# A change to a kernel

A Trainium2 kernel in raw Bass. Each change is traced through the code before it is run; then its result is given, and at the end why.

## The inputs

From the reference program:

~~~python
D_MODEL = 1024
BATCH = 1
SEQ = 512
DEPTH = 2
DEC_BATCH = 8
DEC_SEQ = 1
PAST_LEN = 4096
PAGE_SIZE = 128
N_EVEN = (DEPTH + 1) // 2
N_ODD = DEPTH // 2
CHUNK = 64
CONV_W = 4
EPS = 1e-6
DN_HEADS = 4
DN_DK = 128
DN_DV = 128
DN_QK = DN_HEADS * DN_DK
DN_V = DN_HEADS * DN_DV
DN_CONV_DIM = 2 * DN_QK + DN_V
SSM_HEADS = 8
SSM_P = 64
SSM_INNER = SSM_HEADS * SSM_P
SSM_GROUPS = 2
SSM_N = 128
SSM_CONV_DIM = SSM_INNER + 2 * SSM_GROUPS * SSM_N
MIX_EVEN = DN_V + SSM_INNER
IN_EVEN = DN_CONV_DIM + 2 * DN_HEADS + DN_V + SSM_INNER + SSM_CONV_DIM + SSM_HEADS
GLA_HEADS = 4
GLA_DK = 128
GLA_DV = 256
GLA_K = GLA_HEADS * GLA_DK
GLA_V = GLA_HEADS * GLA_DV
GLA_LR = 16
GLA_NORMALIZER = 16.0
IN_ODD = 2 * GLA_K + 2 * GLA_V + GLA_LR
PEER_HEADS = 8
PEER_DQ = 256
PEER_NKEYS = 128
PEER_TOPK = 16
PEER_N = PEER_NKEYS * PEER_NKEYS
PEER_BLOCK = 256
kernel_name = "hybrid_gdn_ssd_gla_peer_step"
~~~

The reference program's inputs, by name, type and shape:

~~~text
x_prompt: float32 [1, 512, 1024]
x_sample: float32 [8, 1, 1024]
state_dn_conv: float32 [1, 8, 3, 1536]
state_dn: float32 [1, 8, 4, 128, 128]
state_ssm_conv: float32 [1, 8, 3, 1024]
state_ssm: float32 [1, 8, 8, 64, 128]
state_gla: float32 [1, 8, 4, 128, 256]
ln_mix: float32 [2, 1024]
ln_ffn: float32 [2, 1024]
ln_final: float32 [1024]
w_in_even: float32 [1, 1024, 3600]
w_out_even: float32 [1, 1024, 1024]
dn_conv_w: float32 [1, 4, 1536]
dn_a_log: float32 [1, 4]
dn_dt_bias: float32 [1, 4]
dn_norm_w: float32 [1, 128]
ssm_conv_w: float32 [1, 4, 1024]
ssm_conv_b: float32 [1, 1024]
ssm_a_log: float32 [1, 8]
ssm_dt_bias: float32 [1, 8]
ssm_d: float32 [1, 8]
ssm_norm_w: float32 [1, 512]
w_in_odd: float32 [1, 1024, 3088]
gla_w_gate2: float32 [1, 16, 512]
gla_b_gate: float32 [1, 512]
gla_norm_w: float32 [1, 256]
w_out_odd: float32 [1, 1024, 1024]
peer_w_q: float32 [2, 1024, 2048]
peer_keys1: float32 [2, 8, 128, 128]
peer_keys2: float32 [2, 8, 128, 128]
peer_u: float32 [2, 16384, 1024]
peer_v: float32 [2, 16384, 1024]
~~~

## The kernel

This version passes the check below. Parts that the changes do not touch are left out, as marked.

~~~python
import concourse.bass as bass
from concourse import mybir
from contextlib import ExitStack
P = 128
D = 1024
KD = D // P
NP_TOK = 512
NS_TOK = 8
T = NP_TOK + NS_TOK
TH = T // 2
GROUPS = NP_TOK // P
EPS = 1e-6
NKEY = 128
TOPK = 16
PH = 8
TILE = 104
# ... lines 17 to 22 stand in the diff
WSLOTS = 4
GEMMS = [("even_in", 28), ("even_out", 8), ("query0", 16), ("odd_in", 24), ("odd_out", 8), ("query1", 16)]
BLOCKS = dict(GEMMS)
BASE = {name: sum(b for _, b in GEMMS[:k]) for k, (name, _) in enumerate(GEMMS)}
NBLOCKS = sum(BLOCKS.values())
# ... lines 28 to 35 left out
def build_program(nc, io):
# ... lines 37 to 40 left out
    X = mybir.AxisListType.X
    ds = bass.ds
    with ExitStack() as ctx:
# ... lines 44 to 46 left out
        def sem(name):
            if name not in sems:
                sems[name] = ctx.enter_context(nc.semaphore(name))
            return sems[name]
        xT = sb("xT", [P, KD, T])
        h_at = nc.sbuf_base
        hT = sb("hT", [P, KD, T])
# ... lines 54 to 68 left out
        arena = sb("arena", [P, ARENA])
        assert nc.sbuf_base == arena_at + 4 * ARENA
        ps = ctx.enter_context(nc.psum_tensor("ps", [P, 8, 512], f32))
        ident = masks[:, IDENT, :]
# ... lines 73 to 83 left out
            def take(self, *shape, dt=f32):
                n = 1
                for x in shape:
                    n *= x
                words = n // 2 if dt == f16 else n
                v = arena[:, self.at:self.at + words]
                self.at += words
                assert self.at <= self.end, (self.at, self.end)
                if dt != f32:
                    v = v.bitcast(dt)
                if len(shape) == 2:
                    v = v.rearrange("p (a b) -> p a b", a=shape[0])
                if len(shape) == 3:
                    v = v.rearrange("p (a b c) -> p a b c", a=shape[0], b=shape[1])
                return v
# ... lines 99 to 170 left out
        ulo = Region(pr.at).take_r("u_lo", 2, JG * KD, P)
        uring = pr.take(2, JG * KD, P)
# ... lines 173 to 176 left out
        stage = [pr.take(NKEY, TILE) for _ in range(2)]
        h0 = pr.at
        hot_i = pr.take(3, GT, NKEY)
        hot_j = pr.take(3, GT, NKEY)
# ... lines 181 to 184 left out
        ex = Region(r0 + NKEY * TILE, h0)
        hhi = ex.take_r("h_hi", KD, T)
        uhi = ex.take_r("u_hi", 2, JG * KD, P)
        vlo = Region(ex.at).take_r("v_lo", 2, JG, D)
        vring = ex.take(2, JG, D)
        ex = Region(r0, r0 + NKEY * TILE)
        vhi = ex.take_r("v_hi", 2, JG, D)
        gring = ex.take(2, NT * JG, TILE).rearrange("p s (n j) t -> p s n j t", j=JG)
        ex = Region(h0)
        alo = Region(ex.at).take_r("a_lo", 2, JG, T)
        hlo = at_byte("h_lo", h_at, KD, T)
        aring = ex.take(2, JG, T)
        ahi = ex.take_r("a_hi", 2, JG, T)
        tk = Region(r0)
        query = tk.take(2 * PH, T)
        score = tk.take(2 * PH, NKEY)
        cand = tk.take(PH, TOPK * TOPK)
        eq = tk.take(PH * TOPK, TOPK)
        topv = tk.take(2 * PH, TOPK)
        topi = tk.take(2 * PH, TOPK, dt=u32)
        topf = tk.take(2 * PH, TOPK)
        keys = tk.take(2 * PH, NKEY)
        bests = tk.take(PH, TOPK)
# ... lines 208 to 214 stand in the diff
        @block.sync
        def _(sp):
            n = 0
            for dst, src in ((masks[:, :, :], io["masks"]), (xT[:, :, :], io["xT"]), (ln[:, :, :], io["ln"]),
                             (conv_w[:, :, :], io["conv_w"]), (conv_b[:, :], io["conv_b"]),
                             (small_w[:, :, :], io["small_w"]), (glr_w[:, :, :], io["glr_w"]),
                             (head_w[:, :], io["head_w"]), (gate2[:, :], io["gate2"]),
                             (small_b[:, :], io["small_b"].to_broadcast([P, 16])),
                             (a_log[:, :], io["a_log"].to_broadcast([P, 12]))):
                sp.dma_start(dst, src).then_inc(sem("params"), 16)
                n += 1
            assert n == NLOADS
            def load_block(i, u, base):
                sp.dma_start(wring[:, u, :, :].rearrange("p k c -> p (k c)"),
                             io["weights"][ds(WSLOTS * i + (base + u), 1)].rearrange("a p c -> (a p) c"))\
                    .then_inc(sem(f"w_loaded{u}"), 16)
            def stream(name):
                base = BASE[name]
                if base == 0:
                    for u in range(WSLOTS):
                        load_block(0, u, 0)
                with sp.Fori(int(base == 0), BLOCKS[name] // WSLOTS) as i:
                    for u in range(WSLOTS):
# ... lines 238 to 247 stand in the diff
                def store_gates(n, slot):
                    sp.wait_ge(sem("gate_free"), n * GS + (L * NT * GS + GS + 3))
                    sp.dma_start(io["gates"][:, ds(n, 1)].rearrange("p a j t -> p (a j t)"),
                                 stage[slot].rearrange("p j t -> p (j t)")).then_inc(sem(f"stored{slot}"), 16)
# ... lines 252 to 277 stand in the diff
            experts(0)
            stream("odd_in")
            stream("odd_out")
# ... lines 281 to 283 left out
        def _(pool):
            pool.iota(iota[:, :], pattern=[[1, NKEY]], base=0, channel_multiplier=0,
                      allow_small_or_imprecise_dtypes=True).then_inc(sem("iota_ready"), 1)
            pool.dma_start(buf_c, io["conv_buf"]).then_inc(sem("buf_loaded"), 16)
            pool.wait_ge(sem("conv_done"), 21)
            pool.dma_start(io["o_conv_s"], new_c).then_inc(sem("stored"), 16)
            pool.dma_start(io["o_conv_p"], tail_c).then_inc(sem("stored"), 16)
            with pool.Fori(0, GROUPS) as g:
# ... lines 292 to 296 left out
            pool.dma_start(io["o_dn"][:, 0, :], s_dn.rearrange("p h d -> p (h d)")).then_inc(sem("stored"), 16)
            pool.dma_start(io["o_ssm"][:, 0, :], s_ssm).then_inc(sem("stored"), 16)
            pool.dma_start(sm_dn.rearrange("p a d -> p (a d)"), io["s_dn"]).then_inc(sem("even_states"), 16)
            pool.dma_start(sm_ssm.rearrange("p a d -> p (a d)"), io["s_ssm"]).then_inc(sem("even_states"), 16)
            pool.wait_ge(sem("even_sample"), 1)
            pool.dma_start(io["o_dn"][:, 1:9, :], sm_dn.rearrange("p (b h) d -> p b (h d)", b=NS_TOK))\
                .then_inc(sem("even_stored"), 16)
            pool.dma_start(io["o_ssm"][:, 1:9, :], sm_ssm).then_inc(sem("even_stored"), 16)
# ... lines 305 to 310 stand in the diff
                    pool.tensor_tensor(hot, hot, gT[:, ds(n * GT, GT)].rearrange("p (t a) -> p t a", a=1)
                                       .to_broadcast([P, GT, NKEY]), ALU.mult).then_inc(sem("hot_j_ready"), 1)
                with pool.Fori(0, NT) as n:
                    with pool.Fori(0, GS // GTURN) as i:
# ... lines 315 to 325 stand in the diff
            pool.dma_start(sm_gla.rearrange("p a d -> p (a d)"), io["s_gla"]).then_inc(sem("odd_states"), 16)
            pool.wait_ge(sem("odd_group"), GROUPS + 1)
            pool.dma_start(io["o_gla"][:, 0, :], s_gla.rearrange("p h d -> p (h d)")).then_inc(sem("odd_stored"), 16)
            pool.wait_ge(sem("odd_sample"), 1)
            pool.dma_start(io["o_gla"][:, 1:9, :], sm_gla.rearrange("p (b h) d -> p b (h d)", b=NS_TOK))\
# ... lines 331 to 333 left out
            pool.dma_start(io["o_y"], hT[:, :, :]).then_inc(sem("stored"), 16)
# ... lines 335 to 338 left out
        def _(pe):
            def mm(out, lhsT, rhs, start=True, stop=True):
                return pe.matmul(out, lhsT, rhs, start=start, stop=stop)
            def norm(k):
                pe.wait_ge(sem("squares_ready"), k + 1)
                for h in range(2):
                    for c in range(KD):
                        last = mm(ps[:, h, 0:TH], ones, nsq[:, c, h * TH:(h + 1) * TH], c == 0, c == KD - 1)
                last.then_inc(sem("ssq_ready"), 1)
            def gemm(name):
                base = BASE[name]
                with pe.Fori(0, BLOCKS[name] // WSLOTS) as i:
                    for u in range(WSLOTS):
                        pe.wait_ge(sem(f"w_loaded{u}"), i * 16 + 16 * (base // WSLOTS + 1))
                        pe.wait_ge(sem("gemm_free"), WSLOTS * i + (base + u + 1))
# ... lines 354 to 358 left out
            def root_sums(count, nblocks, per):
                pe.wait_ge(sem("sq4_ready"), count)
# ... lines 361 to 371 left out
            pe.wait_ge(sem("gemm_free"), BASE["even_out"] + 2)
# ... lines 373 to 461 left out
            for b in range(NS_TOK):
                for h in range(4):
                    last = mm(ps[:, b, h * P:(h + 1) * P], sm_r[:, h, b:b + 1].to_broadcast([P, P]), ident)
# ... lines 465 to 472 left out
            for b in range(NS_TOK):
                for k in range(4):
                    last = mm(ps[:, b, k * P:(k + 1) * P], sm_xd[:, k, b:b + 1].to_broadcast([P, P]), ident)
# ... lines 476 to 483 left out
            root_sums(4, 4, 2)
            pe.wait_ge(sem("mix_ready"), 1)
            gemm("even_out")
# ... lines 487 to 506 stand in the diff
                pe.wait_ge(sem("hot_j_ready"), k)
                pe.wait_ge(sem("gate_free"), k)
                for t in range(GT):
# ... lines 510 to 512 left out
            def experts(L):
                with pe.Fori(0, NT) as n:
                    with pe.Fori(0, GS // GTURN) as i:
# ... lines 516 to 518 left out
                def product(bank, w, w_hi, x, x_hi, first, final):
                    for h in range(2):
                        cols = slice(h * TH, (h + 1) * TH)
                        mm(ps[:, bank + h, 0:TH], w_hi, x[:, cols], first, False)
                        mm(ps[:, bank + h, 0:TH], w_hi, x_hi[:, cols], False, False)
                    for h in range(2):
                        cols = slice(h * TH, (h + 1) * TH)
# ... lines 526 to 565 stand in the diff
            pe.wait_ge(sem("h_ready"), 3)
            gemm("odd_in")
            pe.wait_ge(sem("gemm_free"), BASE["odd_out"] + 2)
            for h in range(2):
                for c in range(KD):
                    last = mm(ps[0:16, h, 0:TH], glr_w[:, c, :], hT[:, c, h * TH:(h + 1) * TH], c == 0, c == KD - 1)
# ... lines 572 to 579 left out
            with pe.Fori(0, GROUPS) as g:
# ... lines 581 to 586 left out
                for b in range(8):
                    last = pe.transpose(ps[:, 2 + b // 4, (b % 4) * P:(b % 4 + 1) * P], o_sl[:, 8 + b, :], ident)
# ... lines 589 to 592 left out
                for h in range(4):
                    last = pe.transpose(ps[:, 4, h * P:(h + 1) * P], kc[:, h, :], ident)
# ... lines 595 to 636 left out
        def _(act):
            def f(out, in_, func, **k):
                return act.activation(out, in_, func, **k)
# ... lines 640 to 645 left out
            def copies(name, dst):
                base = BASE[name]
                with act.Fori(0, BLOCKS[name] // WSLOTS) as i:
                    for u in range(WSLOTS):
                        act.wait_ge(sem("gemm_done"), WSLOTS * i + (base + u + 1))
                        f(dst[:, ds(WSLOTS * i + u, 1), :].rearrange("p a (b t) -> p (a b) t", b=2),
                          both(2 * (u % 2)), ACT.Copy).then_inc(sem("gemm_free"), 1)
# ... lines 653 to 658 stand in the diff
            norm(0)
            copies("even_in", proj)
            act.wait_ge(sem("gates_abs"), 1)
            f(g_abs, g_abs, ACT.Exp, scale=-1.0).then_inc(sem("act_gates"), 1)
            act.wait_ge(sem("act_gates"), 1)
            f(g_abs, g_abs, ACT.Ln, bias=eps[:, 2:3]).then_inc(sem("act_gates"), 1)
            f(neg_a, a_log[:, :], ACT.Exp).then_inc(sem("act_gates"), 1)
# ... lines 666 to 670 left out
            for r in range(2):
# ... lines 672 to 675 left out
                f(sq4.rearrange("p a (b t) -> p (a b) t", b=2), ps[:, :, 0:TH], ACT.Sqrt,
                  scale=(float(P), 1.0)[r], bias=eps[:, 1 - r:2 - r]).then_inc(sem("roots4_ready"), 1)
            with act.Fori(0, GROUPS) as g:
# ... lines 679 to 681 left out
                f(w_sl, conv[:, :, ds(g * P, P)], ACT.Copy).then_inc(sem("w_cut"), 1)
                at("dec_ready")
                f(dec, dec, ACT.Exp).then_inc(sem("dec_exp"), 1)
                f(egc, gct, ACT.Exp)
                f(erow, ps[:, 0:3, :].rearrange("p b (h i) -> p (b h) i", h=4), ACT.Exp).then_inc(sem("erow_ready"), 1)
                for l in range(1, LEVELS):
                    at("vt_mm", LEVELS - 1, l)
                    f(vt, bank4(6), ACT.Copy).then_inc(sem("vt_ready"), 1)
                at("wt_mm")
                f(wt, bank4(5), ACT.Copy, scale=-1.0).then_inc(sem("wt_ready"), 1)
                at("vn_mm")
                f(vn, bank4(6), ACT.Copy).then_inc(sem("vn_ready"), 1)
            act.wait_ge(sem("even_group"), GROUPS + 1)
            f(sm_val[0:NS_TOK, 0:12], g12[0:NS_TOK, 4, :], ACT.Exp).then_inc(sem("sm_exp"), 1)
            act.wait_ge(sem("even_sample"), 1)
            f(sq4, hT[:, 0:4, :], ACT.Square).then_inc(sem("sq4_ready"), 1)
            act.wait_ge(sem("sums4_ready"), 3)
            f(sq4.rearrange("p a (b t) -> p (a b) t", b=2), ps[:, :, 0:TH], ACT.Sqrt,
              scale=1.0 / P, bias=eps[:, 0:1]).then_inc(sem("roots4_ready"), 1)
            act.wait_ge(sem("ssm_gated"), 1)
            f(sq4, hT[:, 4:8, :], ACT.Square).then_inc(sem("sq4_ready"), 1)
            act.wait_ge(sem("sums4_ready"), 4)
            f(sq4[:, 0:2, :].rearrange("p a (b t) -> p (a b) t", b=2), ps[:, 0:4, 0:TH], ACT.Sqrt,
              scale=1.0 / 256, bias=eps[:, 0:1]).then_inc(sem("roots4_ready"), 1)
# ... lines 706 to 720 stand in the diff
                      ps[:, 2 * pair(s):2 * pair(s) + 2, :].rearrange("p b (t j) -> p j b t", j=NKEY), ACT.Copy)\
                        .then_inc(sem("gate_free"), 1)
                def tile(n, slot, stored):
                    act.wait_ge(sem(f"stored{slot}"), stored)
                    with act.Fori(0, GS // GTURN) as i:
                        for s in range(GTURN):
                            step(n, slot, GTURN * i + s, s)
                    step(n, slot, GS - 1, GTURN)
                with act.Fori(0, NT // 2) as i:
                    tile(2 * i, 0, 16 * i + 16 * (L * (NT // 2 + 1) + 1))
# ... lines 731 to 753 stand in the diff
                cut_u(0, 0)
                cut_u(1, 0)
                gelu(0, 0)
# ... lines 757 to 768 stand in the diff
            norm(2)
            copies("odd_in", oproj)
            act.wait_ge(sem("glr_mm"), 1)
            f(split(glrT[0:16]), both(0, 16), ACT.Copy).then_inc(sem("glr_ready"), 1)
            act.wait_ge(sem("gk_abs"), 1)
            f(gk2, gk2, ACT.Exp, scale=-1.0).then_inc(sem("act_gk"), 1)
            f(sm_a2, sm_a2, ACT.Exp, scale=-1.0).then_inc(sem("act_gk"), 1)
# ... lines 776 to 779 left out
            f(sm_a, sm_a, ACT.Exp, scale=1.0 / 16).then_inc(sem("sm_alpha"), 1)
            f(oproj[:, 16:24, :], oproj[:, 16:24, :], ACT.Silu).then_inc(sem("gates_silu"), 1)
            with act.Fori(0, GROUPS) as g:
# ... lines 783 to 785 left out
                f(gk_sl, gk[:, ds(g, 1), :].rearrange("p a b -> p (a b)"), ACT.Copy)
                f(o_sl, oproj[:, 0:16, ds(g * P, P)], ACT.Copy).then_inc(sem("odd_cut"), 1)
                at("v_mm")
                f(vtok, ps[:, 2:4, :].rearrange("p b (v i) -> p (b v) i", v=4), ACT.Copy).then_inc(sem("vtok_ready"), 1)
                at("dm_ready")
                f(e_q, dm, ACT.Exp)
                f(e_k, dm, ACT.Exp, scale=-1.0)
                f(e_b, bt, ACT.Exp)
                f(dl, dl, ACT.Exp).then_inc(sem("exps_ready"), 1)
            act.wait_ge(sem("odd_sample"), 1)
            f(o_sq, hT[:, :, :], ACT.Square).then_inc(sem("sq4_ready"), 1)
            act.wait_ge(sem("sums4_ready"), 5)
            f(o_r.rearrange("p a (b t) -> p (a b) t", b=2), ps[:, :, 0:TH], ACT.Sqrt,
# ... lines 799 to 803 left out
        def _(dve):
            tt, stt, tsc, cp = dve.tensor_tensor, dve.scalar_tensor_tensor, dve.tensor_scalar, dve.tensor_copy
            SUB, ADD, MUL = ALU.subtract, ALU.add, ALU.mult
            def signal(name):
                dve.drain()
                dve.sem_inc(sem(name), 1)
# ... lines 810 to 816 left out
            def residual(name):
                base = BASE[name]
                with dve.Fori(0, BLOCKS[name] // WSLOTS) as i:
                    for u in range(WSLOTS):
                        dve.wait_ge(sem("gemm_done"), WSLOTS * i + (base + u + 1))
                        x = xT[:, ds(WSLOTS * i + u, 1), :].rearrange("p a (b t) -> p (a b) t", b=2)
                        tt(x, both(2 * (u % 2)), x, ADD).then_inc(sem("gemm_free"), 1)
# ... lines 824 to 830 left out
            with dve.Fori(0, 20) as n:
                dve.wait_ge(sem("gemm_free"), n + 3)
# ... lines 833 to 842 left out
                dve.sem_inc(sem("conv_done"), 1)
# ... lines 844 to 885 left out
            with dve.Fori(0, GROUPS) as g:
# ... lines 887 to 916 left out
                tt(pmat, mask4(IDENT), pmat, SUB).then_inc(sem("p0_ready"), 1)
# ... lines 918 to 955 left out
                dve.sem_inc(sem("even_group"), 1)
# ... lines 957 to 1018 left out
            def top16(L, n, src, vals, idx, count):
                for k in range(count):
                    dve.max(vals(k)[:, 0:8], src(k))
                dve.drain()
                for k in range(count):
                    dve.max_index(idx(k)[:, 0:8], vals(k)[:, 0:8], src(k))
                dve.drain()
                for k in range(count):
                    dve.match_replace(out=src(k), in_to_replace=vals(k)[:, 0:8], in_values=src(k), imm_value=-3e38)
                dve.drain()
                for k in range(count):
                    dve.max(vals(k)[:, 8:16], src(k))
                dve.drain()
                for k in range(count):
                    dve.max_index(idx(k)[:, 8:16], vals(k)[:, 8:16], src(k))
                dve.drain()
            def peer(L):
                norm(2 * L + 1)
                R = slice(0, TILE)
                dve.wait_ge(sem("iota_ready"), 1)
                dve.wait_ge(sem("keys_loaded"), 16 * (L + 1))
                signal("topk_free")
                with dve.Fori(0, NT) as n:
                    dve.wait_ge(sem("score_ready"), n + (L * NT + 1))
                    cp(iota16, iota[:, 0:TOPK])
                    top16(L, n, lambda k: score[R, k, :], lambda k: topv[R, k, :], lambda k: topi[R, k, :], 2 * PH)
                    dve.sem_inc(sem("topk_free"), 1)
                    cp(topf[R], topi[R])
                    for h in range(PH):
                        tt(cand[R, h, :].rearrange("p (a b) -> p a b", a=TOPK),
                           topv[R, 2 * h, :].rearrange("p (a b) -> p a b", b=1).to_broadcast([TILE, TOPK, TOPK]),
# ... lines 1050 to 1064 stand in the diff
                        cp(posf[R], posu[R])
                        dve.drain()
                        tt(eq[R], posf[R].rearrange("p h (k a) -> p (h k) a", a=1).to_broadcast([TILE, PH * TOPK, TOPK]),
                           iota16[R].rearrange("p (k a) -> p k a", k=1).to_broadcast([TILE, PH * TOPK, TOPK]), ALU.is_equal)
                        dve.drain()
                        for h in range(PH):
                            e = eq[R, h * TOPK:(h + 1) * TOPK, :]
                            tt(e, e, topf[R, 2 * h + side:2 * h + side + 1, :].to_broadcast([TILE, TOPK, TOPK]), MUL)
# ... lines 1073 to 1078 stand in the diff
                    cp(idx1T[:, cols], ps[:, 4, 0:TILE])
                    cp(idx2T[:, cols], ps[:, 4, TILE:2 * TILE])
                    cp(gT[:, cols], ps[:, 4, 2 * TILE:3 * TILE])
                    dve.drain()
                def step(n, s):
                    dve.wait_ge(sem("gate_mm"), n + (L * NT * GS + 1))
                    at = ds(n * GT, GT)
                    def hot(idx):
                        return (iota[:, :].rearrange("p (a i) -> p a i", a=1).to_broadcast([P, GT, NKEY]),
                                idx[:, at].rearrange("p (t a) -> p t a", a=1).to_broadcast([P, GT, NKEY]), ALU.is_equal)
                    tt(hot_j[:, hot_slot(s)], *hot(idx2T)).then_inc(sem("hot_eq_ready"), 1)
                    tt(hot_i[:, hot_slot(s)], *hot(idx1T)).then_inc(sem("hot_i_ready"), 1)
                with dve.Fori(0, NT) as n:
                    with dve.Fori(0, GS // GTURN) as i:
# ... lines 1093 to 1102 stand in the diff
                    dve.wait_ge(sem("ahi_ready"), m * (2 * JG) + (slot * JG + L * NKEY + j + 1))
                    tt(alo[:, slot, j, :], aring[:, slot, j, :], ahi[:, slot, j, :].bitcast(f32), SUB).then_inc(sem("act_ready"), 1)
# ... lines 1105 to 1118 stand in the diff
                        if nxt is not None and c < JG:
                            rest_a(nxt, nxt_m, c)
                        if new_m is not None and JG <= c < JG + UCUT:
                            rest_u(slot, new_m, c - JG)
                    dve.drain()
                dve.wait_ge(sem("hhi_ready"), L + 1)
                tt(hlo[:, :, :], hT[:, :, :], hhi[:, :, :].bitcast(f32), SUB).then_inc(sem("h_split"), 1)
                for slot in range(2):
                    for k in range(UCUT):
                        rest_u(slot, 0, k)
# ... lines 1129 to 1138 stand in the diff
            peer(0)
            norm(2)
            dve.wait_ge(sem("odd_loads"), 16)
            dve.wait_ge(sem("gk_sample_mm"), 1)
            tt(gk, ps[:, 4:8, :], gbias.rearrange("p (a c) -> p a c", a=1).to_broadcast([P, GROUPS, 512]), ADD)
            tt(sm_a, ps[:, 2, 0:32].rearrange("p (h b) -> p h b", h=4),
               head_w[:, 11:15].rearrange("p (h b) -> p h b", b=1).to_broadcast([P, 4, NS_TOK]), ADD)
# ... lines 1146 to 1152 left out
            tt(sm_a, sm_a, sm_a2, SUB).then_inc(sem("sm_gk"), 1)
            tt(gk, gk, gk2, SUB)
# ... lines 1155 to 1158 left out
            dve.sem_inc(sem("s_ready"), 1)
# ... lines 1160 to 1162 left out
            with dve.Fori(0, GROUPS) as g:
# ... lines 1164 to 1170 left out
                tt(chunks(dl), b16[:, :, GC - 1:GC].to_broadcast([P, 16, GC]), b16, SUB).then_inc(sem("dm_ready"), 1)
# ... lines 1172 to 1193 left out
                dve.sem_inc(sem("odd_group"), 1)
# ... lines 1195 to 1210 left out
            dve.sem_inc(sem("gla_states_new"), 1)
# ... lines 1212 to 1226 left out
INPUTS = dict(
# ... lines 1228 to 1232 left out
OUTPUTS = dict(
# ... lines 1234 to 1243 left out
    return np.ascontiguousarray(np.stack(m, axis=1).astype(np.float32))
def kernel(**inp):
# ... lines 1246 to 1248 left out
    A = {k: np.asarray(v) for k, v in inp.items()}
# ... lines 1250 to 1254 left out
    def cols(v):
        return v.reshape(-1, P).T
    we, wo = A["w_in_even"][0], A["w_in_odd"][0]
    qkv, a_in, b_in, gate, z, xbc, dt_in = np.split(we, [1536, 1540, 1544, 2056, 2568, 3592], axis=1)
# ... lines 1259 to 1261 left out
    keys = [np.stack([A["peer_keys1"][l], A["peer_keys2"][l]], axis=1).reshape(16, NKEY, P).transpose(2, 0, 1)
            for l in range(2)]
    conv_buf = np.concatenate([A["state_dn_conv"][0], A["state_ssm_conv"][0]], axis=2)
    ins = dict(
# ... lines 1266 to 1271 left out
        small_w=rows(np.concatenate([a_in, dt_in, b_in], axis=1)),
        glr_w=rows(glr),
        head_w=np.concatenate([cols(A["dn_norm_w"][0]), cols(A["ssm_norm_w"][0]),
                               cols(np.repeat(A["ssm_d"][0], 64)), cols(A["gla_norm_w"][0]),
                               cols(A["gla_b_gate"][0]), zero((P, 1), np.float32)], axis=1),
# ... lines 1277 to 1284 left out
        keys0=keys[0], keys1=keys[1],
        weights=np.concatenate([blocks(np.concatenate([qkv, xbc, gate, z], axis=1)), blocks(A["w_out_even"][0]),
                                blocks(A["peer_w_q"][0]), blocks(np.concatenate([qk, v_in, og], axis=1)),
                                blocks(A["w_out_odd"][0]), blocks(A["peer_w_q"][1])], axis=0),
    )
    for l in range(2):
        u = A["peer_u"][l].reshape(NKEY, NG, JG, KD, P)
        ins[f"u{l}"] = u.transpose(1, 4, 2, 3, 0).reshape(NG, P, JG * D)
        v = A["peer_v"][l].reshape(NKEY, NG, JG, D)
        ins[f"v{l}"] = v.transpose(1, 0, 2, 3).reshape(NG, P, JG * D)
# ... lines 1295 to 1297 left out
    io = {k: nc.dram_tensor("in_" + k, s, f32, kind="ExternalInput").ap() for k, s in INPUTS.items()}
    for k, s in INPUTS.items():
        assert ins[k].shape == s and ins[k].dtype == np.float32, (k, ins[k].shape, s)
    io.update({k: nc.dram_tensor("out_" + k, s, f32, kind="ExternalOutput").ap() for k, s in OUTPUTS.items()})
# ... lines 1302 to 1307 stand in the diff
    tail = r["out_o_conv_p"].transpose(1, 2, 0).reshape(1, 1, 3, 2560)
    new = r["out_o_conv_s"].transpose(3, 1, 2, 0).reshape(1, NS_TOK, 3, 2560)
    dn = r["out_o_dn"].reshape(P, 9, 4, P).transpose(1, 2, 0, 3)[None]
# ... lines 1311 to 1315 left out
~~~

## The check

Each version is built for the chip and then run in the instruction-level simulator with its race detector on. The run must end, and the outputs must be finite and agree with the reference within bounds. A version can fail by a data race, a semaphore race, a deadlock, NaN or inf, wrong values, a read of memory that it has not written, or a refusal by the build. The simulator fills memory that was never written with NaN and refuses most reads of bytes that still belong to an earlier tile.

## Change 1, to the kernel above

~~~diff
--- before.py
+++ after.py
@@ -17,6 +17,10 @@
 NT = T // TILE
 JG = 2
 NG = NKEY // JG
+AT = 4
+AG = AT * NT
+NN = NG - AG
+VSLOT = (0, 2, 1, 3)
 GT = 8
 GS = TILE // GT
 GTURN = 6
@@ -208,7 +212,11 @@
         bestj = tk.take(PH, TOPK, dt=u32)
         posu = tk.take(PH, TOPK, dt=u32)
         posf = tk.take(PH, TOPK)
+        diff = tk.take(PH, TOPK)
+        query_tile = tk.take(2 * PH, TILE)
         res = tk.take(3, P)
+        ahead = tk.take(2, JG, T)
+        assert tk.at <= h0
         ssum = tk.take(PH)
         iota16 = tk.take(TOPK)
         block = ctx.enter_context(nc.Block())
@@ -238,10 +246,12 @@
                         sp.wait_ge(sem("gemm_done"), WSLOTS * i + (base + u - WSLOTS + 1))
                         load_block(i, u, base)
             def experts(L):
-                def load(what, ring, slot, g):
+                def load(what, ring, slot, g, place=None):
                     sp.dma_start(ring[:, slot].rearrange("p a b -> p (a b)"),
                                  io[what][L][ds(g, 1)].rearrange("a p c -> (a p) c"))\
-                        .then_inc(sem(f"{what}_loaded{slot}"), 16)
+                        .then_inc(sem(f"{what}_loaded{slot if place is None else place}"), 16)
+                def load_v(place, g):
+                    load("v", vring if place < 2 else uring, place % 2, g, place)
                 def load_gates(slot, g):
                     sp.dma_start(gring[:, slot],
                                  io["gates"][:, :, ds(g * JG, JG), :]).then_inc(sem(f"g_loaded{slot}"), 16)
@@ -252,26 +262,52 @@
                 sp.wait_ge(sem("h_ready"), 2 * L + 2)
                 for slot in range(2):
                     load("u", uring, slot, slot)
+                with sp.Fori(0, AG // 2) as m:
+                    for slot in range(2):
+                        sp.wait_ge(sem("half_done"), m * (4 * JG) + (2 * JG * (slot + 1) + 2 * L * AG * JG))
+                        load("u", uring, slot, 2 * m + (slot + 2))
+                        sp.wait_ge(sem("half_free"), m * (4 * JG) + (2 * JG * (slot + 1) + 2 * L * AG * JG + 2))
+                        sp.dma_start(io["ahead"][ds(2 * m + slot, 1)].rearrange("a p c -> (a p) c"),
+                                     ahead[:, slot].rearrange("p j t -> p (j t)")).then_inc(sem(f"put{slot}"), 16)
                 with sp.Fori(0, NT // 2) as i:
                     store_gates(2 * i, 0)
                     store_gates(2 * i + 1, 1)
                 store_gates(NT - 1, 0)
                 sp.wait_ge(sem("stored1"), 16 * (NT // 2) * (L + 1) + 16)
                 for slot in range(2):
-                    load("v", vring, slot, slot)
+                    load_v(slot, AG + slot)
                 sp.wait_ge(sem("stored0"), 16 * (NT // 2 + 1) * (L + 1) + 16)
                 for slot in range(2):
-                    load_gates(slot, slot)
-                with sp.Fori(1, NG // 2) as m:
+                    load_gates(slot, AG + slot)
+                with sp.Fori(1, NN // 2) as m:
                     for slot in range(2):
-                        sp.wait_ge(sem("pre_done"), m * (2 * JG) + (JG * (slot - 1) + L * NKEY))
-                        load("u", uring, slot, 2 * m + slot)
+                        sp.wait_ge(sem("pre_done"), m * (2 * JG) + (JG * (slot - 1) + L * NN * JG))
+                        load("u", uring, slot, 2 * m + (slot + AG))
                         sp.wait_ge(sem("gated"), m * (2 * JG) + (JG * (slot - 1) + L * NKEY))
-                        load_gates(slot, 2 * m + slot)
+                        load_gates(slot, 2 * m + (slot + AG))
                         sp.wait_ge(sem("y_done"), m * (2 * KD) + (KD * (slot - 1) + L * KD * NG))
-                        load("v", vring, slot, 2 * m + slot)
+                        load_v(slot, 2 * m + (slot + AG))
+                for slot in range(2):
+                    sp.wait_ge(sem(f"put{slot}"), 16 * (AG // 2) * (L + 1) + 16)
+                def load_ahead(slot, g, vs):
+                    sp.wait_ge(sem("gated"), g * JG + (L * NKEY + (NN - 1) * JG))
+                    load_gates(slot, g)
+                    sp.wait_ge(sem("y_done"), g * KD + (L * KD * NG + (NN - 1) * KD))
+                    sp.dma_start(aring[:, slot].rearrange("p j t -> p (j t)"),
+                                 io["ahead"][ds(g, 1)].rearrange("a p c -> (a p) c"))\
+                        .then_inc(sem(f"a_loaded{slot}"), 16)
+                    for k, place in vs:
+                        load_v(place, g + k)
+                load_ahead(0, 0, ((0, VSLOT[0]), (1, VSLOT[1])))
+                load_ahead(1, 1, ((1, VSLOT[2]), (2, VSLOT[3])))
+                with sp.Fori(0, AG // 4 - 1) as m:
+                    for k in range(4):
+                        load_ahead(k % 2, 4 * m + (k + 2), ((2, VSLOT[k]),))
+                for k in range(2):
+                    load_ahead(k, AG - 2 + k, ())
             for slot in range(2):
                 sp.sem_inc(sem(f"stored{slot}"), 16)
+                sp.sem_inc(sem(f"put{slot}"), 16)
             stream("even_in")
             stream("even_out")
             stream("query0")
@@ -305,6 +341,10 @@
             def peer(L):
                 pool.wait_ge(sem("h_ready"), 2 * L + 2)
                 pool.dma_start(keys, io["keys"][L]).then_inc(sem("keys_loaded"), 16)
+                pool.wait_ge(sem("gemm_free"), BASE[f"query{L}"] + BLOCKS[f"query{L}"] + 2)
+                with pool.Fori(0, NT) as n:
+                    pool.wait_ge(sem("score_mm"), n + (L * NT + 1))
+                    pool.tensor_copy(query_tile, query[:, :, ds(n * TILE, TILE)]).then_inc(sem("query_ready"), 1)
                 def step(n, s):
                     pool.wait_ge(sem("hot_eq_ready"), n + (L * NT * GS + 1))
                     hot = hot_j[:, hot_slot(s)]
@@ -315,11 +355,18 @@
                         for s in range(GTURN):
                             step(n * GS + i * GTURN + s, s)
                     step(n * GS + (GS - 1), GTURN)
-                with pool.Fori(0, NG // 2) as m:
+                def rest_v(place, t):
+                    pool.wait_ge(sem("vhi_ready"), t + (L * NG + 1))
+                    hi, lo, full = (uhi, ulo, uring) if place >= 2 else (vhi, vlo, vring)
+                    k = place % 2
+                    pool.tensor_tensor(lo[:, k], full[:, k], hi[:, k].bitcast(f32),
+                                       ALU.subtract).then_inc(sem("v_ready"), 1)
+                with pool.Fori(0, NN // 2) as m:
                     for slot in range(2):
-                        pool.wait_ge(sem("vhi_ready"), 2 * m + (L * NG + slot + 1))
-                        pool.tensor_tensor(vlo[:, slot], vring[:, slot], vhi[:, slot].bitcast(f32),
-                                           ALU.subtract).then_inc(sem("v_ready"), 1)
+                        rest_v(slot, 2 * m + slot)
+                with pool.Fori(0, AG // 4) as m:
+                    for k in range(4):
+                        rest_v(VSLOT[k], 4 * m + (k + NN))
             peer(0)
             pool.wait_ge(sem("h_ready"), 3)
             pool.dma_start(gbias, io["gbias"].to_broadcast([P, 512])).then_inc(sem("odd_loads"), 16)
@@ -487,20 +534,35 @@
             def retrieval(L):
                 pe.wait_ge(sem("gemm_free"), BASE[f"query{L}"] + BLOCKS[f"query{L}"] + 2)
                 pe.wait_ge(sem("keys_loaded"), 16 * (L + 1))
-                for n in range(NT):
-                    pe.wait_ge(sem("score_free"), L * NT + n + 1)
+                def scores(n):
+                    pe.wait_ge(sem("query_ready"), n + (L * NT + 1))
+                    pe.wait_ge(sem("score_free"), n + (L * NT + 1))
                     for k in range(2 * PH):
                         last = mm(ps[0:TILE, k // 4, (k % 4) * P:(k % 4 + 1) * P],
-                                  query[:, k, n * TILE:(n + 1) * TILE], keys[:, k, :])
+                                  query_tile[:, k, :], keys[:, k, :])
                     last.then_inc(sem("score_mm"), 1)
-                    if n:
-                        chosen(L, n - 1)
-                chosen(L, NT - 1)
-            def chosen(L, n):
-                pe.wait_ge(sem("chosen"), L * NT + n + 1)
-                for k in range(3):
-                    last = pe.transpose(ps[:, 4, k * TILE:(k + 1) * TILE], res[0:TILE, k, :], ident[0:TILE, 0:TILE])
-                last.then_inc(sem("chosen_mm"), 1)
+                def pre_ahead(slot, m):
+                    pe.wait_ge(sem(f"u_loaded{slot}"), 16 * m + 16 * (L * NG // 2 + 1))
+                    for j in range(JG):
+                        for h in range(2):
+                            pe.wait_ge(sem("half_free"), m * (4 * JG) + (2 * JG * slot + 2 * L * AG * JG + 2 * j + h + 1))
+                            for c in range(KD):
+                                last = mm(ps[:, 5 + h, 0:TH], uring[:, slot, j * KD + c, :],
+                                          hT[:, c, h * TH:(h + 1) * TH], c == 0, c == KD - 1)
+                            last.then_inc(sem("half_done"), 1)
+                def tile(n):
+                    for k in range(AT):
+                        pre_ahead(k % 2, n * (AT // 2) + k // 2)
+                    pe.wait_ge(sem("chosen"), n + (L * NT + 1))
+                    for k in range(3):
+                        last = pe.transpose(ps[:, 4, k * TILE:(k + 1) * TILE], res[0:TILE, k, :], ident[0:TILE, 0:TILE])
+                    last.then_inc(sem("chosen_mm"), 1)
+                scores(0)
+                with pe.Fori(0, NT - 1) as n:
+                    scores(n + 1)
+                    tile(n)
+                tile(NT - 1)
+                pe.wait_ge(sem("half_free"), 2 * (L + 1) * AG * JG + 2)
             def step(n, s, L):
                 k = n + (L * NT * GS + 1)
                 pe.wait_ge(sem("hot_i_ready"), k)
@@ -526,40 +588,47 @@
                         last = mm(ps[:, bank + h, 0:TH], w, x_hi[:, cols], False, final)
                     return last
                 def pre(slot, m):
-                    pe.wait_ge(sem("u_ready"), 2 * m + (L * NG + slot + 1))
+                    pe.wait_ge(sem("u_ready"), 2 * m + (L * NN + slot + 1))
                     for j in range(JG):
-                        pe.wait_ge(sem("pre_free"), m * (2 * JG) + (slot * JG + L * NKEY + j + 1))
+                        pe.wait_ge(sem("pre_free"), m * (2 * JG) + (slot * JG + L * NN * JG + j + 1))
                         for c in range(KD):
                             last = product(2 * j, ulo[:, slot, j * KD + c, :], uhi[:, slot, j * KD + c, :],
                                            hlo[:, c, :], hhi[:, c, :], c == 0, c == KD - 1)
                         last.then_inc(sem("pre_done"), 1)
-                def out(slot, m):
-                    pe.wait_ge(sem("v_ready"), 2 * m + (L * NG + slot + 1))
-                    pe.wait_ge(sem("act_ready"), m * (2 * JG) + (slot * JG + L * NKEY + JG))
+                def out(slot, t, place):
+                    pe.wait_ge(sem("v_ready"), t + (L * NG + 1))
+                    pe.wait_ge(sem("act_ready"), t * JG + (L * NKEY + JG))
                     for c in range(KD):
-                        pe.wait_ge(sem("y_free"), m * (2 * KD) + (slot * KD + L * KD * NG + c + 1))
-                        cols = slice(c * P, (c + 1) * P)
+                        pe.wait_ge(sem("y_free"), t * KD + (L * KD * NG + c + 1))
                         for j in range(JG):
-                            last = product(4 + 2 * (c % 2), vlo[:, slot, j, cols], vhi[:, slot, j, cols],
-                                           alo[:, slot, j, :], ahi[:, slot, j, :], j == 0, j == JG - 1)
+                            if place < 2:
+                                lo, hi = (v[:, place, j, c * P:(c + 1) * P] for v in (vlo, vhi))
+                            else:
+                                lo, hi = (v[:, place - 2, j * KD + c, :] for v in (ulo, uhi))
+                            last = product(4 + 2 * (c % 2), lo, hi, alo[:, slot, j, :], ahi[:, slot, j, :],
+                                           j == 0, j == JG - 1)
                         last.then_inc(sem("y_done"), 1)
                 pe.wait_ge(sem("gate_free"), (L + 1) * NT * GS + 3)
                 pe.wait_ge(sem("h_split"), L + 1)
                 pre(0, 0)
-                with pe.Fori(0, NG // 2 - 1) as m:
+                with pe.Fori(0, NN // 2 - 1) as m:
                     pre(1, m)
-                    out(0, m)
+                    out(0, 2 * m, 0)
                     pre(0, m + 1)
-                    out(1, m)
-                pre(1, NG // 2 - 1)
-                out(0, NG // 2 - 1)
-                out(1, NG // 2 - 1)
+                    out(1, 2 * m + 1, 1)
+                pre(1, NN // 2 - 1)
+                out(0, NN - 2, 0)
+                out(1, NN - 1, 1)
+                with pe.Fori(0, AG // 4) as m:
+                    for k in range(4):
+                        out(k % 2, 4 * m + (k + NN), VSLOT[k])
             def peer(L):
                 norm(2 * L + 1)
                 pe.wait_ge(sem("h_ready"), 2 * L + 2)
                 gemm(f"query{L}")
                 retrieval(L)
                 experts(L)
+            pe.sem_inc(sem("score_mm"), 1)
             pe.sem_inc(sem("gate_mm"), 2)
             peer(0)
             norm(2)
@@ -653,6 +722,7 @@
             act.wait_ge(sem("params"), 16 * NLOADS)
             act.wait_ge(sem("eps_ready"), 1)
             act.sem_inc(sem("gemm_free"), 2)
+            act.sem_inc(sem("half_free"), 2)
             act.sem_inc(sem("gate_free"), 3)
             act.sem_inc(sem("pre_free"), 2)
             act.sem_inc(sem("score_free"), 1)
@@ -706,15 +776,35 @@
             def peer(L):
                 norm(2 * L + 1)
                 copies(f"query{L}", query)
-                with act.Fori(0, NT) as n:
-                    act.wait_ge(sem("score_mm"), n + (L * NT + 1))
-                    act.wait_ge(sem("topk_free"), n + (L * NT + 1))
+                def scores(n):
+                    act.wait_ge(sem("score_mm"), n + (L * NT + 2))
+                    act.wait_ge(sem("topk_free"), n + (L * (NT + 1) + 1))
                     f(score[0:TILE].rearrange("p (b k) i -> p b (k i)", b=4), ps[0:TILE, 0:4, :], ACT.Copy)\
                         .then_inc(sem("score_ready"), 1)
                     act.wait_ge(sem("score_ready"), n + (L * NT + 1))
                     act.sem_inc(sem("score_free"), 1)
+                def best(n):
                     act.wait_ge(sem("best_diff"), n + (L * NT + 1))
-                    f(bests[0:TILE], posf[0:TILE], ACT.Exp).then_inc(sem("best_exp"), 1)
+                    f(diff[0:TILE], diff[0:TILE], ACT.Exp).then_inc(sem("best_exp"), 1)
+                def gelu_ahead(slot, m):
+                    act.wait_ge(sem(f"put{slot}"), 16 * m + 16 * (L * AG // 2 + 1))
+                    for k in range(2 * JG):
+                        act.wait_ge(sem("half_done"), m * (4 * JG) + (2 * JG * slot + 2 * L * AG * JG + k + 1))
+                        f(ahead[:, slot, k // 2, (k % 2) * TH:(k % 2 + 1) * TH], ps[:, 5 + k % 2, 0:TH],
+                          ACT.Gelu_apprx_tanh).then_inc(sem("half_free"), 1)
+                def tile_ahead(n, more=True):
+                    for k in range(AT):
+                        gelu_ahead(k % 2, n * (AT // 2) + k // 2)
+                        if k == 1 and more:
+                            scores(n + 1)
+                        if k == 2:
+                            best(n)
+                scores(0)
+                with act.Fori(0, NT - 1) as n:
+                    tile_ahead(n)
+                tile_ahead(NT - 1, False)
+                for slot in range(2):
+                    act.wait_ge(sem(f"put{slot}"), 16 * (AG // 2) * (L + 1) + 16)
                 def step(tile, slot, k, s):
                     act.wait_ge(sem("gate_mm"), tile * GS + k + (L * NT * GS + 3))
                     f(stage[slot][:, :, ds(k * GT, GT)].rearrange("p j (b t) -> p j b t", b=2),
@@ -731,23 +821,25 @@
                     tile(2 * i + 1, 1, 16 * i + 16 * (L * (NT // 2) + 1))
                 tile(NT - 1, 0, 16 * (NT // 2) + 16 * (L * (NT // 2 + 1) + 1))
                 def cut_u(slot, m):
-                    act.wait_ge(sem(f"u_loaded{slot}"), 16 * m + 16 * (L * NG // 2 + 1))
+                    act.wait_ge(sem(f"u_loaded{slot}"), 16 * m + 16 * (L * NG // 2 + AG // 2 + 1))
                     f(uhi[:, slot], uring[:, slot], ACT.Copy).then_inc(sem("uhi_ready"), 1)
-                def cut_v(slot, m):
-                    act.wait_ge(sem(f"v_loaded{slot}"), 16 * m + 16 * (L * NG // 2 + 1))
-                    f(vhi[:, slot], vring[:, slot], ACT.Copy).then_inc(sem("vhi_ready"), 1)
+                def cut_v(place, count):
+                    before = L * (NN // 2 + AG // 4 if place < 2 else AG // 4)
+                    act.wait_ge(sem(f"v_loaded{place}"), 16 * count + 16 * (before + 1))
+                    hi, full = (uhi, uring) if place >= 2 else (vhi, vring)
+                    f(hi[:, place % 2], full[:, place % 2], ACT.Copy).then_inc(sem("vhi_ready"), 1)
                 def gelu(slot, m):
                     for j in range(JG):
-                        act.wait_ge(sem("pre_done"), m * (2 * JG) + (slot * JG + L * NKEY + j + 1))
+                        act.wait_ge(sem("pre_done"), m * (2 * JG) + (slot * JG + L * NN * JG + j + 1))
                         f(split(aring[:, slot, j, :]), both(2 * j), ACT.Gelu_apprx_tanh).then_inc(sem("pre_free"), 1)
-                def cut_a(slot, m):
+                def cut_a(slot, t):
                     for j in range(JG):
-                        act.wait_ge(sem("gated"), m * (2 * JG) + (slot * JG + L * NKEY + j + 1))
+                        act.wait_ge(sem("gated"), t * JG + (L * NKEY + j + 1))
                         f(ahi[:, slot, j, :], aring[:, slot, j, :], ACT.Copy).then_inc(sem("ahi_ready"), 1)
                 def group(slot, m):
                     act.wait_ge(sem("y_free"), m * (2 * KD) + (slot * KD + (L * NG - 1) * KD + 2))
                     gelu(slot, m)
-                    cut_a(slot, m)
+                    cut_a(slot, 2 * m + slot)
                     cut_v(slot, m)
                 act.wait_ge(sem("stored1"), 16 * (NT // 2) * (L + 1) + 16)
                 f(hhi[:, :, :], hT[:, :, :], ACT.Copy).then_inc(sem("hhi_ready"), 1)
@@ -757,12 +849,24 @@
                 act.wait_ge(sem("stored0"), 16 * (NT // 2 + 1) * (L + 1) + 16)
                 cut_a(0, 0)
                 cut_v(0, 0)
-                with act.Fori(0, NG // 2 - 1) as m:
+                with act.Fori(0, NN // 2 - 1) as m:
                     group(1, m)
                     cut_u(0, m + 1)
                     group(0, m + 1)
                     cut_u(1, m + 1)
-                group(1, NG // 2 - 1)
+                group(1, NN // 2 - 1)
+                def v_count(place, m):
+                    return m + (NN // 2 if place < 2 else 0)
+                cut_v(VSLOT[0], v_count(VSLOT[0], 0))
+                with act.Fori(0, AG // 4 - 1) as m:
+                    for k in range(4):
+                        cut_a(k % 2, 4 * m + (k + NN))
+                        after = VSLOT[(k + 1) % 4]
+                        cut_v(after, v_count(after, m + (k + 1) // 4))
+                for k in range(4):
+                    cut_a(k % 2, NG - 4 + k)
+                    if k < 3:
+                        cut_v(VSLOT[k + 1], v_count(VSLOT[k + 1], AG // 4 - 1))
             act.wait_ge(sem("even_stored"), 32)
             act.wait_ge(sem("stored"), 64)
             peer(0)
@@ -1050,15 +1154,8 @@
                            topv[R, 2 * h + 1, :].rearrange("p (a b) -> p a b", a=1).to_broadcast([TILE, TOPK, TOPK]), ADD)
                     dve.drain()
                     top16(L, n, lambda k: cand[R, k, :], lambda k: bests[R, k, :], lambda k: bestj[R, k, :], PH)
-                    tt(posf[R], bests[R], bests[R, :, 0:1].to_broadcast([TILE, PH, TOPK]), SUB)\
+                    tt(diff[R], bests[R], bests[R, :, 0:1].to_broadcast([TILE, PH, TOPK]), SUB)\
                         .then_inc(sem("best_diff"), 1)
-                    dve.wait_ge(sem("best_exp"), n + (L * NT + 1))
-                    dve.reduce_sum(ssum[R], bests[R], axis=X)
-                    dve.drain()
-                    dve.reciprocal(ssum[R], ssum[R])
-                    dve.drain()
-                    tt(res[R, 2, :].rearrange("p (h k) -> p h k", h=PH), bests[R],
-                       ssum[R].rearrange("p (h a) -> p h a", a=1).to_broadcast([TILE, PH, TOPK]), MUL)
                     for side, (op, by) in enumerate(((ALU.logical_shift_right, 4), (ALU.bitwise_and, 15))):
                         tsc(posu[R], bestj[R], by, None, op)
                         dve.drain()
@@ -1073,6 +1170,14 @@
                         dve.drain()
                         dve.reduce_sum(res[R, side, :], eq[R], axis=X)
                         dve.drain()
+                    dve.wait_ge(sem("best_exp"), n + (L * NT + 1))
+                    dve.reduce_sum(ssum[R], diff[R], axis=X)
+                    dve.drain()
+                    dve.reciprocal(ssum[R], ssum[R])
+                    dve.drain()
+                    tt(res[R, 2, :].rearrange("p (h k) -> p h k", h=PH), diff[R],
+                       ssum[R].rearrange("p (h a) -> p h a", a=1).to_broadcast([TILE, PH, TOPK]), MUL)
+                    dve.drain()
                     dve.sem_inc(sem("chosen"), 1)
                     dve.wait_ge(sem("chosen_mm"), n + (L * NT + 1))
                     cols = ds(n * TILE, TILE)
@@ -1093,10 +1198,13 @@
                         for s in range(GTURN):
                             step(n * GS + i * GTURN + s, s)
                     step(n * GS + (GS - 1), GTURN)
-                def gate(slot, m):
+                def gate(slot, m, ahead=False):
                     dve.wait_ge(sem(f"g_loaded{slot}"), 16 * m + 16 * (L * NG // 2 + 1))
+                    if ahead:
+                        dve.wait_ge(sem(f"a_loaded{slot}"), 16 * m + 16 * ((L * AG - NN) // 2 + 1))
                     for j in range(JG):
-                        dve.wait_ge(sem("pre_free"), m * (2 * JG) + (slot * JG + L * NKEY + j + 3))
+                        if not ahead:
+                            dve.wait_ge(sem("pre_free"), m * (2 * JG) + (slot * JG + L * NN * JG + j + 3))
                         a = aring[:, slot, j, :].rearrange("p (n t) -> p n t", n=NT)
                         tt(a, a, gring[:, slot, :, j, :], MUL).then_inc(sem("gated"), 1)
                 def rest_a(slot, m, j):
@@ -1105,14 +1213,14 @@
                 UCUT = 4
                 def rest_u(slot, m, k):
                     if k == 0:
-                        dve.wait_ge(sem("uhi_ready"), 2 * m + (L * NG + slot + 1))
+                        dve.wait_ge(sem("uhi_ready"), 2 * m + (L * NN + slot + 1))
                     blocks = slice(k * JG * KD // UCUT, (k + 1) * JG * KD // UCUT)
                     last = tt(ulo[:, slot, blocks, :], uring[:, slot, blocks, :], uhi[:, slot, blocks, :].bitcast(f32), SUB)
                     if k == UCUT - 1:
                         last.then_inc(sem("u_ready"), 1)
-                def turn(slot, m, nxt=None, nxt_m=None, new_m=None):
+                def turn(slot, m, nxt=None, nxt_m=None, new_m=None, ahead=False):
                     if nxt is not None:
-                        gate(nxt, nxt_m)
+                        gate(nxt, nxt_m, ahead)
                     for c in range(KD):
                         dve.wait_ge(sem("y_done"), m * (2 * KD) + (slot * KD + L * KD * NG + c + 1))
                         tt(split(xT[:, c, :]), both(4 + 2 * (c % 2)), split(xT[:, c, :]), ADD).then_inc(sem("y_free"), 1)
@@ -1129,10 +1237,15 @@
                 gate(0, 0)
                 for j in range(JG):
                     rest_a(0, 0, j)
-                with dve.Fori(0, NG // 2 - 1) as m:
+                with dve.Fori(0, NN // 2 - 1) as m:
                     turn(0, m, 1, m, m + 1)
                     turn(1, m, 0, m + 1, m + 1)
-                turn(0, NG // 2 - 1, 1, NG // 2 - 1)
+                turn(0, NN // 2 - 1, 1, NN // 2 - 1)
+                turn(1, NN // 2 - 1, 0, NN // 2, ahead=True)
+                with dve.Fori(NN // 2, NG // 2 - 1) as m:
+                    turn(0, m, 1, m, ahead=True)
+                    turn(1, m, 0, m + 1, ahead=True)
+                turn(0, NG // 2 - 1, 1, NG // 2 - 1, ahead=True)
                 turn(1, NG // 2 - 1)
                 signal("x_ready")
             dve.sem_inc(sem("y_free"), 2)
@@ -1302,6 +1415,7 @@
     for k in ("keys", "u", "v"):
         io[k] = [io[f"{k}0"], io[f"{k}1"]]
     io["gates"] = nc.dram_tensor("gates", (P, NT, NKEY, TILE), f32, kind="Internal").ap()
+    io["ahead"] = nc.dram_tensor("ahead", (AG, P, JG * T), f32, kind="Internal").ap()
     build_program(nc, io)
     r = run_bass_kernel_spmd(nc, [{"in_" + k: v for k, v in ins.items()}], core_ids=[0]).results[0]
     y = r["out_o_y"].transpose(2, 1, 0).reshape(T, D)
~~~

### Trace

1. Hunks in order.
 - Constants: AT=4, AG=20, NN=44, VSLOT=(0,2,1,3). Also NT=5, T=520, TH=260, NG=64, GS=13.
 - Arena: `diff`, `query_tile`, `ahead` join `tk`.
 - SP: u loads during retrieval, puts of `ahead` to DRAM, groups reordered (20..63, then 0..19), `load_ahead`, v places 2 and 3 in `uring`, new semaphores put0/1, a_loaded0/1, v_loaded2/3.
 - Pool: `query_tile` copies, `rest_v`.
 - PE: `scores`, `pre_ahead` on banks 5 and 6, `out(slot, t, place)`, an initial `score_mm` of 1.
 - ACT: `half_free` seed 2, `scores`, `best`, `gelu_ahead`, new `cut_v` counts.
 - DVE: softmax moved after the index work; `gate`/`turn` gain `ahead`.
 - Host: Internal tensor `ahead`.

2. Space in `tk`, words: query 8320, score 2048, cand 2048, eq 2048, topv/topi/topf 768, keys 2048, bests 128, bestj/posu/posf 384, diff 128, query_tile 1664, res 384, ahead 2080; total 22048. The two stages span 2·13312 = 26624, so `assert tk.at <= h0` holds if r0 is the start of stage, as the `ex` regions imply (that line is left out). ssum and iota16 add 24.

3. `query_tile`. Pool waits `score_mm` ≥ n+5L+1 before overwriting. Seeded with 1, n=0 passes, n=1 needs 2 (scores(0) complete), and L=1, n=0 needs 6 = 1+5. PE waits `query_ready` ≥ n+5L+1. Query itself is complete by `gemm_free` ≥ BASE+BLOCKS+2, with 2 the seed. ACT waits `score_mm` ≥ n+5L+2, which matches the seed.

4. `topk_free` gets one signal plus five increments per layer, 6 in all. The new wait n+6L+1 asks 7 at L=1, n=0, met only by the layer's own signal. `score_free` ≥ n+5L+1 keeps banks 0-3 until ACT has copied them.

5. Half products. Per layer 20·2·2 = 80 halves, and `2 * L * AG * JG` = 80L. Half k waits `half_free` ≥ k+1; with seed 2 that means half k-2 has been read, and banks alternate 5, 6. ACT waits `half_done` ≥ k+1 and reads bank 5+k%2 into the matching column half. Bank 4 (transposes) and 0-3 (scores) are separate, so no bank is shared. At the end PE waits `half_free` ≥ 80(L+1)+2, before gate steps reuse the banks.

6. Does `ahead` get overwritten under its store? `gelu_ahead` waits put ≥ 16m+16(10L+1): m=0 takes the seed, m=1 needs 32, the first store landed. SP stores after `half_free` ≥ 8m+4(slot+1)+80L+2, so all four halves are written. The final ACT wait, 160(L+1)+16, comes before stage[0] is written over `ahead`.

7. `uring` in retrieval. Groups 0,1 are loaded, then 2m+slot+2 up to 20,21, each after `half_done` for the group that held the slot. `cut_u` at m=0 waits 16·(32L+11), the eleventh load of the slot, group 20+slot. The later loop adds m=1..21, giving 32 per slot. The `hT` that PE reads is overlaid by `hlo` only after `hhi_ready`, which ACT gives after all gelus.

8. Is there a cycle in retrieval? PE: scores(0), scores(1), four pre_ahead, chosen(0). ACT: scores(0), gelu 0, gelu 1, scores(1), gelu 2, best(0), gelu 3. scores(1) on ACT needs top16(0), whose input is score_ready(0). best(0) needs best_diff(0), independent of PE. Group 2 needs put0 and the reload of u, and SP reaches both after group 0. DVE gets best_exp(0), releases chosen(0), gets its transposes. The last tile drops only scores(5). No cycle results.

9. Moved softmax. `diff` is written by DVE, exponentiated by ACT in place, and read after `best_exp`. `posf` and `bests` are no longer shared with ACT. A `dve.drain()` stands between the last write to `res` and `dve.sem_inc(sem("chosen"), 1)`. The next tile touches `res` only after `chosen_mm`.

10. Present groups t=0..43. pre_done, pre_free, uhi_ready and u_ready use NN-based layer totals (88 or 44), equal to increments issued: cut_u runs 2+2·21 = 44. gated, act_ready, ahi_ready, v_ready, vhi_ready and y_done keep full totals over 64 groups.

11. Switch at t=44. `load_ahead(0, 0, …)` waits gated ≥ 128L+86 and y_done ≥ 512L+344, so t=42 is out. aring[0], aliased with alo[0], and vring[0] are free. uring[0] goes to place 2: PE issued pre(43) before out(42), and the Trainium skill's TensorE page says matmuls complete in program order, so pre(42) is finished. Place 3 is loaded after y_done of t=43. uhi[0] and uhi[1] are free likewise.

12. Middle: g=4m+k+2 waits for ahead group g-2 to be gated and out, then reloads aring[g%2] and puts v group g+2 into VSLOT[k], the place of g-2. At m=3, k=3: g=17, v group 19. The last two loads are 18 and 19. Every ahead group q has place VSLOT[q%4], as in PE's `out(k % 2, 4 * m + (k + NN), VSLOT[k])` and Pool.

13. v_loaded counts: places 0,1 get 22+5 = 27 per layer, places 2,3 get 5. `before` gives 27L or 5L. t=44 has count 22 on place 0, t=45 count 0 on place 2, t=48 count 23 on place 0 through m+(k+1)//4. ACT emits vhi_ready in t order, matching Pool.

14. a_loaded: at m=22, L=0 the value is 352+16·(-21) = 16; at L=1, (20-44)//2 = -12 gives 176 = 160+16. g_loaded at m=22 is 368, the 23rd load. DVE turn(43) gates t=44 first, needing only out(42), already on its way; turn(44) gates t=45, needing out(43), whose y_free came from the previous turn. The ACT write of ahi for t is ordered behind out(t-2) through y_done, a_loaded and gated. No stall there.

15. DRAM `ahead`: SP waits both final put counts before reading, so a read cannot overtake a store. Layer 1 stores follow a_loaded waits of layer 0 through x_ready and the later norm. v in `uring` has block j·KD+c, equal to column j·1024+c·128. The Pool subtraction touches SBUF only, and PSUM operands stay on ACT, DVE and PE.

16. Semaphores grow by nine names; the existing total is not printed in full, so its distance to the limit is not formed. Seeds on PE, ACT and SP precede the first counted increments on the same semaphores.

17. Forecast: no fault was met. The riskiest new access is v data loaded into `uring` while `pre` could still read it; `sp.wait_ge(sem("y_done"), g * KD + (L * KD * NG + (NN - 1) * KD))` closes it. The version should pass, with small residual risk in unprinted allocations.

Verdict before the run: it passes the check (chance of passing: 84 in 100).

### Result

The version passed the check.

## Why change 1 passed

A near version failed with a data race:

~~~text
RaceCondition: Single-core race (core 0)
WRITE(arena) without proper synchronization with prior op READ(arena) which is DVE instruction #2544, but this WRITE is only synchronized with DVE instructions through #2478.
Prior Instruction I-9953 : DVE MaxIndex out=[dt.uint32@arena_set+19864:[[38224, 104], [1, 8]]] in=[dt.float32@arena_set+19608:[[38224, 104], [1, 8]], dt.float32@arena_set+13456:[[38224, 104], [1, 128]]] 
Current Instruction I-7773 : ACT Activation wait:S[topk_free]>=R[Activation_tmp_7770] out=[dt.float32@arena_set+13456:[[38224, 104], [1, 2048]]] in=[dt.float32@ps_set:[[4096, 104], [1, 2048]], 0, 1, 0] func=ActivationFunctionType.Copy  update:S[score_ready]++1
~~~

From that version to this one:

~~~diff
--- before.py
+++ after.py
@@ -779,5 +779,5 @@
                 def scores(n):
                     act.wait_ge(sem("score_mm"), n + (L * NT + 2))
-                    act.wait_ge(sem("topk_free"), n + (L * NT + 1))
+                    act.wait_ge(sem("topk_free"), n + (L * (NT + 1) + 1))
                     f(score[0:TILE].rearrange("p (b k) i -> p b (k i)", b=4), ps[0:TILE, 0:4, :], ACT.Copy)\
                         .then_inc(sem("score_ready"), 1)
~~~

The easiest place to break is the reuse of `score`. DVE runs `signal("topk_free")` once per layer and then `dve.sem_inc(sem("topk_free"), 1)` after each of 5 tiles: 6 increments per layer. ACT in this version waits `n + (L * (NT + 1) + 1)`. In layer 1 the copy for tile 1 needs 8: six from layer 0, the layer's signal, and tile 0's `top16` done.

The near version waited `n + (L * NT + 1)`, which is 7 there. The signal alone meets it, so ACT instruction I-7773 could write `score` while DVE I-9953 still read it. The offsets fit: that MaxIndex reads `score` row 0 and writes columns 8 on of `topi`, so it belongs to the second `max_index` pass of `top16`. That the pair is layer 1, tile 0 against tile 1 is likely; the message names neither. Layer 0 is right under both formulas.

The kernel before the change held the short formula too. There ACT waited `best_diff` of tile n before it copied tile n+1, and `best_diff` follows `top16` on `score`. The change puts `scores(n + 1)` ahead of `best(n)`, so only the `topk_free` count orders the pair. The rule comes from the code's counts and the race message: where only the `topk_free` count orders the pair, its wait must count every increment of earlier layers.

On a chip. No chip run of this version is shown, and a pass in the simulator leaves that open.

The trace in hindsight. The forecast was right. Step 4 decided it: "one signal plus five increments per layer, 6 in all", so layer 1 tile 0 asks 7. It did not run tile 1, where the value is 8, nor say that moving `scores` ahead of `best` removed the `best_diff` protection. Step 8 does state that scores(1) needs top16(0). One clause of step 6 is false: by step 2's sizes `ahead` starts 19968 words after r0, past the 13312 words of `stage[0]`, so `stage[1]` overlays it; the ACT wait precedes writes to both stages, so the order still holds. Step 2 rested on left-out lines for the value of r0, and step 16 left the semaphore total unformed; the build's acceptance settles both doubts. The near run shows `score` as a tighter place than the `uring` reuse named in step 17.

To carry over. When a copy is moved ahead of a wait that followed the old reader, recount the remaining semaphore in the second layer and second tile, including any once-per-layer signal in the stride.
